# A change to a kernel

A Trainium2 kernel in Tile for eight cores. Each change is traced through the code before it is run; then its result is given, and at the end why.

## The inputs

From the reference program:

~~~python
D_MODEL = 1024
BATCH = 1
SEQ = 1024
DEPTH = 1
CHUNK = 64
Q_BLOCK = 128
PLE_DIM = 256
GDN_HEADS = 4
GDN_DK = 128
GDN_DV = 128
GDN_CONV = 4
MLA_HEADS = 4
MLA_NOPE = 128
MLA_ROPE = 64
MLA_V = 128
MLA_Q_LORA = 384
MLA_KV_LORA = 256
ROPE_THETA = 10000.0
D_FF = 2816
FFN_CONV = 3
ALPHA = (2.0 * DEPTH) ** 0.25
BETA = (8.0 * DEPTH) ** -0.25
NORM_EPS = 1e-6
GDN_QK = GDN_HEADS * GDN_DK
GDN_VW = GDN_HEADS * GDN_DV
D_IN = 2 * GDN_QK + 2 * GDN_VW + 2 * GDN_HEADS + MLA_Q_LORA + MLA_KV_LORA + MLA_ROPE
D_MIX = GDN_VW + MLA_HEADS * MLA_V
kernel_name = "hybrid_gdn_mla_convffn_deepnorm"
_drawn_inputs = setup_float32
def setup_float32(seed: int = 0) -> dict:
    key = jax.random.key(0)
    ks = jax.random.split(key, 24)
    f32 = jnp.float32
    L = DEPTH
    def nrm(k, shape, scale):
        return jax.random.normal(k, shape, f32) * scale
    dt = jnp.exp(jax.random.uniform(ks[5], (L, GDN_HEADS), f32, math.log(1e-3), math.log(1e-1)))
    return {
        "x": nrm(ks[0], (BATCH, SEQ, D_MODEL), 1.0),
        "p": nrm(ks[1], (L, BATCH, SEQ, PLE_DIM), 1.0),
        "w_in": nrm(ks[2], (L, D_MODEL, D_IN), D_MODEL ** -0.5),
        "gdn_conv_w": nrm(ks[3], (L, GDN_CONV, 2 * GDN_QK + GDN_VW), GDN_CONV ** -0.5),
        "gdn_a_log": jnp.log(jax.random.uniform(ks[4], (L, GDN_HEADS), f32, 1.0, 16.0)),
        "gdn_dt_bias": dt + jnp.log(-jnp.expm1(-dt)),
        "gdn_norm_g": 1.0 + nrm(ks[6], (L, GDN_DV), 0.02),
        "mla_q_norm_g": 1.0 + nrm(ks[7], (L, MLA_Q_LORA), 0.02),
        "mla_w_q_up": nrm(ks[8], (L, MLA_Q_LORA, MLA_HEADS * (MLA_NOPE + MLA_ROPE)), MLA_Q_LORA ** -0.5),
        "mla_kv_norm_g": 1.0 + nrm(ks[9], (L, MLA_KV_LORA), 0.02),
        "mla_w_kv_up": nrm(ks[10], (L, MLA_KV_LORA, MLA_HEADS * (MLA_NOPE + MLA_V)), MLA_KV_LORA ** -0.5),
        "w_out": nrm(ks[11], (L, D_MIX, D_MODEL), BETA * D_MIX ** -0.5),
        "ln1_g": 1.0 + nrm(ks[12], (L, D_MODEL), 0.02),
        "ln1_b": nrm(ks[13], (L, D_MODEL), 0.02),
        "ffn_w_up": nrm(ks[14], (L, D_MODEL, 2 * D_FF), D_MODEL ** -0.5),
        "ffn_conv_w": nrm(ks[15], (L, FFN_CONV, 2 * D_FF), FFN_CONV ** -0.5),
        "ffn_conv_b": nrm(ks[16], (L, 2 * D_FF), 0.01),
        "ffn_w_down": nrm(ks[17], (L, D_FF, D_MODEL), BETA * D_FF ** -0.5),
        "ple_w_gate": nrm(ks[18], (L, D_MODEL, D_MODEL), D_MODEL ** -0.5),
        "ple_b_gate": nrm(ks[19], (L, D_MODEL), 0.01),
        "ple_w_proj": nrm(ks[20], (L, PLE_DIM, D_MODEL), BETA * PLE_DIM ** -0.5),
        "ln2_g": 1.0 + nrm(ks[21], (L, D_MODEL), 0.02),
        "ln2_b": nrm(ks[22], (L, D_MODEL), 0.02),
    }
def setup_float32(seed=0):
    import zlib
    import numpy as np
    out = dict(_drawn_inputs(seed))
    spreads = {}
    factors = {'gdn_a_log': 2.87,
     'gdn_norm_g': 39.16,
     'mla_q_norm_g': 8.0,
     'mla_kv_norm_g': 8.0,
     'ln1_g': 2.844,
     'ln1_b': 2.722,
     'ffn_conv_b': 8.0,
     'ple_b_gate': 200.0,
     'ln2_g': 20.707,
     'ln2_b': 21.331}
    for name, (base, spread) in spreads.items():
        noise = np.random.default_rng([zlib.crc32(name.encode()), seed]).standard_normal(out[name].shape)
        drawn = base * np.exp(spread * noise) if base else spread * noise
        out[name] = __import__('jax').numpy.asarray(drawn.astype(out[name].dtype))
    for name, factor in factors.items():
        out[name] = (out[name] * factor).astype(out[name].dtype)
    return out
def setup_inputs():
    return {k: jnp.asarray(v).astype(jnp.bfloat16) for k, v in setup_float32(0).items()}
~~~

## The kernel

This version passes the check below. Parts that the changes do not touch are left out, as marked.

~~~python
import ml_dtypes
import numpy as np
import concourse.bass as bass
from concourse import mybir
from concourse.libnrt import PhysicalAddress, get_dma_mask_from_physical, logical_to_physical_core_id
F32 = mybir.dt.float32
BF = mybir.dt.bfloat16
ALU = mybir.AluOpType
ACT = mybir.ActivationFunctionType
AX = mybir.AxisListType
RG = [list(range(8))]
ALPHA = 2.0**0.25
EPS = 1e-6
# ... lines 14 to 21 left out
def _tables():
# ... lines 23 to 29 left out
    mats.append((blk(8) & (s < t)) * 1.0)
    for n in (8, 16, 32, 64):
        mats.append((blk(2 * n) & (t // n % 2 == 0) & (s // n % 2 == 1)) * -1.0)
    constb = _bf(np.concatenate(mats, 1))
    inv = 10000.0 ** (-np.arange(0, 64, 2, dtype=np.float64) / 64)
    ang = np.arange(1024)[:, None] * inv[None, :]
    cos, sin = np.cos(ang), np.sin(ang)
# ... lines 37 to 43 stand in the diff
        for r in range(2):
            mk[c, r] = np.where(key_chunk <= 2 * c + r, 0.0, -BIG)
    ind = np.zeros((2, 4, 128))
    ind[0, :, :64] = 1
    ind[1, :, 64:] = 1
    sel = np.zeros((8, 128, 9))
# ... lines 50 to 56 left out
        self.pool, self.at, self.end = pool, base, end
    def tile(self, shape, dtype, name, bufs=1):
        n = 4 if dtype == F32 else 2
        for d in shape[1:]:
            n *= d
        n = (n + 31) // 32 * 32
        off = self.at
        self.at += n * bufs
        assert self.at <= self.end, (name, self.at, self.end)
        return self.pool.tile(shape, dtype, name=name, offset=off, bufs=bufs), off
def kernel(tc, ins, outs):
    nc = tc.nc
    V, S, G, T = nc.vector, nc.scalar, nc.gpsimd, nc.tensor
    ins = {k: v[tuple(slice(None) for _ in v.shape)] for k, v in ins.items()}
    I = {k: v[0] for k, v in ins.items()}
    pid = nc.sync.partition_id()
    constb_h, ropet_h, ropef_h, mk_h, ind_h, sel_h = [nc.inline_tensor(a, name=f"tbl{i}") for i, a in enumerate(_tables())]
# ... lines 74 to 77 left out
    def mm(out, l, r, start, stop, **kw):
        return T.matmul(out, l, r, start=start, stop=stop, **kw)
    def bc(ap, axis, n):
        a = ap.unsqueeze(axis)
        sh = list(a.shape)
        sh[axis] = n
        return a.to_broadcast(sh)
    nosync = mybir.DependencyInfo(mybir.DependencyClass.NoSync, mybir.DependencyReason.DATA)
    def after(inst, prev):
        tc.add_manual_dep(inst.ins, prev.ins.name, nosync, reason="activation table order")
        return inst
    def last_send():
        return next(i.name for i in reversed(nc.cur_bb.bb.instructions) if type(i).__name__.startswith("InstRemoteDMABroadcast"))
    flat = lambda t: t[:].rearrange("p a b -> p (a b)")
    bulk = []
    def ld(dst, src, behind=None):
        i = nc.sync.dma_start(out=dst, in_=src)
        if behind is not None:
            tc.add_manual_dep(i.ins, behind, sync_dep, reason="leave the queue to the exchange")
        if len(bulk) >= 3:
            tc.add_manual_dep(i.ins, bulk[-3], sync_dep, reason="keep the queue short ahead of the exchanges")
        bulk.append(i.ins.name)
    with tc.sbuf_pool(name="sb", bufs=1) as pool, tc.psum_pool(name="psA", bufs=4) as psA, tc.psum_pool(
        name="psB", bufs=1
    ) as psB:
        def bankA():
            return psA.tile([128, 512], F32, name="bankA")
        def bankB():
            return psB.tile([128, 512], F32, name="bankB", bufs=4, offset=0)
# ... lines 107 to 115 left out
        RA = _Region(pool, oA, oB)
        A = lambda shape, dt, name: RA.tile(shape, dt, name)[0]
        x_t = A([128, 1024], BF, "x_t")
        cb = A([128, 9, 128], BF, "cb")
        sel = A([128, 9], F32, "sel")
        colsE = A([128, 48], F32, "colsE")
        colsF = A([128, 22], F32, "colsF")
        colsL = A([128, 176], F32, "colsL")
        bgate = A([1, 1024], BF, "bgate")
        pp = A([128, 1024], BF, "pp")
# ... lines 126 to 133 stand in the diff
        WUP = [128, 8, 2, 256]
        w_out = at([128, 8, 1024], BF, "w_out", oB)
        w_pg = at([128, 8, 1024], BF, "w_pg", oB + 16 * KB)
        wup, wdn = [None] * 11, [None] * 11
        for j in range(2):
            wup[j] = at(WUP, BF, f"wup{j}", oC + j * 8 * KB)
        w_k = at([128, 8, 512], BF, "w_k", oD)
        w_ab = at([128, 8, 704], BF, "w_ab", oD + 8192)
        w_v = at([128, 8, 512], BF, "w_v", oD + 19584)
        w_q = at([128, 8, 512], BF, "w_q", oD + 27776)
        w_z = at([128, 8, 512], BF, "w_z", oD + 35968)
        def load_wup(j, off=None, behind=None):
            if off is not None:
                wup[j] = at(WUP, BF, f"wup{j}", off)
            for g in range(2):
                c0 = g * 2816 + j * 256
                ld(wup[j][:, :, g, :], I["ffn_w_up"][:, c0 : c0 + 256].rearrange("(k p) n -> p k n", p=128), behind)
        def load_wdn(j, behind=None):
            wdn[j] = at([128, 2, 1024], BF, f"wdn{j}", oE + (j + (j > 4)) * 4 * KB)
            ld(wdn[j][:], I["ffn_w_down"][j * 256 : (j + 1) * 256, :].rearrange("(k p) n -> p k n", p=128), behind)
        eG1, eG2, eM, eC = oE, oE + 31 * KB, oE + 54 * KB, oE + 86 * KB
        R1, R2, RM, RC = (
# ... lines 156 to 160 left out
        G1 = lambda shape, dt, name, bufs=1: R1.tile(shape, dt, name, bufs)[0]
        G2 = lambda shape, dt, name, bufs=1: R2.tile(shape, dt, name, bufs)[0]
        M = lambda shape, dt, name, bufs=1: RM.tile(shape, dt, name, bufs)[0]
        C = lambda shape, dt, name, bufs=1: RC.tile(shape, dt, name, bufs)[0]
        Q4 = [128, 4, 128]
# ... lines 166 to 172 stand in the diff
        pT = C([128, 12, 131], BF, "pT")
        xT = C([128, 8, 131], BF, "xT")
        halo, oHalo = RM.tile([3, 1024], BF, "halo")
        def load_win(tl, a, b, t0=0):
            ld(tl[:, :, t0 : t0 + b - a], I["w_in"][:, a:b].rearrange("(k p) n -> p k n", p=128))
        rowsE = M([48, 128], BF, "rowsE")
        rowsF = M([22, 128], BF, "rowsF")
# ... lines 180 to 183 left out
        qr = M([66, 4, 128], BF, "qr")
# ... lines 185 to 198 left out
        load_win(w_q, 0, 512)
        G.dma_start(out=ad[:, 0, :], in_=ins["gdn_a_log"].to_broadcast([128, 4]))
        G.dma_start(out=ad[:, 1, :], in_=ins["gdn_dt_bias"].to_broadcast([128, 4]))
        G.dma_start(out=rowsF[0:3, :], in_=ins["mla_q_norm_g"].rearrange("o (c f) -> (o c) f", f=128))
        G.dma_start(out=rowsF[3:5, :], in_=ins["mla_kv_norm_g"].rearrange("o (c f) -> (o c) f", f=128))
        G.dma_start(out=rowsF[5:6, :], in_=ins["gdn_norm_g"])
        G.dma_start(out=rowsF[6:14, :], in_=ins["ln1_g"].rearrange("o (c f) -> (o c) f", f=128))
# ... lines 206 to 217 stand in the diff
        def load_w_out(h, behind=None):
            ld(w_out[:, 4 * h : 4 * h + 4, :], I["w_out"][512 * h : 512 * h + 512, :].rearrange("(k p) n -> p k n", p=128), behind)
        def load_w_pg(h, behind=None):
            ld(w_pg[:, 4 * h : 4 * h + 4, :], I["ple_w_gate"][512 * h : 512 * h + 512, :].rearrange("(k p) n -> p k n", p=128), behind)
# ... lines 222 to 256 left out
        f512 = lambda name: pool.tile([128, 512], F32, name=name, tag="f512", offset=oF, bufs=3)
        oF = eG1 + 25 * KB
        def proj(base, wt, bank, grp, st):
            if grp[0] == 0:
                st["ps"] = bank()
            elif grp[0] == 3:
                st["ps"] = bank()
            ps = st["ps"]
            for d in grp:
                n = d % 3
                for k in range(8):
                    mm(ps[:, n * 131 : (n + 1) * 131], wt[:, k, d * 128 : (d + 1) * 128], xT[:, k, :], k == 0, k == 7)
            if grp[-1] == 2:
                V.tensor_copy(pT[:, base : base + 3, :].rearrange("p a b -> p (a b)"), ps[:, 0:393])
            if grp[-1] == 3:
                S.copy(pT[:, base + 3, :], ps[:, 0:131])
        def conv(base, bank, grp, st):
            if grp[0] == 0:
                st["cv"] = bank()
            cv = st["cv"]
# ... lines 277 to 288 stand in the diff
        for k in range(8):
            mm(ps_ab[:, 0:8], xT[:, k, 3:131], w_b8[:, k, :], k == 0, k == 7)
        ab = G1([128, 8], F32, "ab")
        V.tensor_tensor(ab[:, 0:4], ps_ab[:, 0:4], ad[:, 1, :], ALU.add)
# ... lines 293 to 303 left out
        sb = G1([128, 4], F32, "sb")
# ... lines 305 to 329 left out
        i_set6 = after(S.preload_act_table_set("natural_log_exp_and_others"), i_silu)
# ... lines 331 to 346 left out
        V.tensor_tensor(ksb[:], ps_sb[:], flat(kT), ALU.mult)
        kp = G2(Q4, BF, "kp")
        V.tensor_tensor(flat(kp), ksb[:], rk[:], ALU.mult)
        Eq = G2(Q4, BF, "Eq")
        for h in range(4):
            after(S.activation(Eq[:, h, :], ps_rq[:, h * 128 : (h + 1) * 128], ACT.Exp, bias=ngc[:, h : h + 1]), i_set6)
        ex = G2([128, 12], F32, "ex")
# ... lines 354 to 360 stand in the diff
            T.transpose(tbe[:, h, :], Eq[:, h, :], ident)
        El8 = G1(Q4, BF, "El8")
        V.tensor_tensor(El8[:], tbe[:, 0:4, :], bc(cb[:, 4, :], 1, 4), ALU.mult)
        proj(8, w_v, bankB, (3,), sv)
        kvs = M([128, 640], BF, "kvs")
        G.memset(kvs[:, 512:640], 0.0)
        st = M([128, 8], F32, "st")
        kvf = M([128, 320], F32, "kvf")
# ... lines 369 to 375 stand in the diff
            if a == 0:
                pst[nm] = bankB()
            for k in range(a, b):
                mm(pst[nm][:, 0 : c1 - c0], xT[:, k, 3:131], w_ab[:, k, c0:c1], k == 0, k == 7)
        def f_kv():
            f_lat("kv", 6, 8, 384, 704)
# ... lines 382 to 389 stand in the diff
            G.tensor_tensor(rt[:, 1, :], kvf[:, 288:320], sin_, ALU.mult)
            G.tensor_tensor(rt[:, 2, :], kvf[:, 256:288], sin_, ALU.mult)
            G.tensor_tensor(rt[:, 3, :], kvf[:, 288:320], cos_, ALU.mult)
            G.tensor_tensor(kr[:, 0:32], rt[:, 0, :], rt[:, 1, :], ALU.subtract)
            G.tensor_tensor(kr[:, 32:64], rt[:, 2, :], rt[:, 3, :], ALU.add)
# ... lines 395 to 412 left out
        rhsu, oRhsu = R2.tile([128, 4, 256], BF, "rhsu")
        kdq = G2([128, 4, 256], BF, "kdq")
        vT = G2(Q4, BF, "vT")
        qT = G2(Q4, BF, "qT")
        base = G2([128, 4, 256], BF, "base")
        egr, oEgr = R2.tile(Q4, BF, "egr")
        qsq = G2(Q4, BF, "qsq")
        rq = G2([128, 4], F32, "rq")
        ptT = M([128, 2, 128], BF, "ptT")
        def f_tbk():
# ... lines 423 to 427 left out
        def f_r0():
            ps_r0 = bankA()
            for h in range(4):
                o = ps_r0[:, h * 128 : (h + 1) * 128]
                mm(o, gB[:, 0, h, :], Uinc, True, False)
                mm(o, gB[:, 1, h, :], Uinc, False, True)
            S.activation(flat(egr), ps_r0[:], ACT.Exp)
        G.tensor_tensor(base[:, :, 0:128], bc(ident, 1, 4), bc(ex[:, 4:8], 2, 128), ALU.mult)
        def f_tbv():
# ... lines 437 to 443 stand in the diff
                mm(ps_qk[:, h * 128 : (h + 1) * 128], kp[:, h, :], qT[:, h, :], True, True)
            V.tensor_tensor(kdq[:, :, 128:256], ps_qk[:].rearrange("p (a b) -> p a b", b=128), Eq[:], ALU.mult)
        def f_qn():
# ... lines 447 to 471 stand in the diff
            V.tensor_tensor(cqT[:], tbq[:, 0:3, :], bc(colsF[:, 0:3], 2, 128), ALU.mult)
        def f_wkT():
            tbw = tbankB()
            for h in range(4):
                for l in range(2):
                    T.transpose(tbw[:, h * 2 + l, :], w_kv[:, l, h * 256 : h * 256 + 128], ident)
            S.copy(wkT[:], tbw[:])
        def f_qnope():
            ps = bankB()
            for h in range(4):
                for k in range(3):
                    mm(ps[:, h * 128 : (h + 1) * 128], w_qu[:, k, h * 192 : h * 192 + 128], cqT[:, k, :], k == 0, k == 2)
# ... lines 484 to 497 stand in the diff
                mm(ps[:, h * 128 : (h + 1) * 128], wkT[:, h * 2 + l, :], qn[:, h, :], True, True)
            S.activation(qa[:, l].rearrange("p a b -> p (a b)"), ps[:], ACT.Copy, scale=colsF[:, 3 + l : 4 + l])
        ps_zt = {}
        def f_z(a, b):
            if a == 0:
                ps_zt["z"] = bankA()
            for k in range(a, b):
                mm(ps_zt["z"][:], xT[:, k, 3:131], w_z[:, k, :], k == 0, k == 7)
        def f_pp(n):
            if n == 0:
                tb = tbankA()
                for k in range(2):
                    T.transpose(tb[:, k, :], p_t[:, k * 128 : (k + 1) * 128], ident)
                V.tensor_copy(ptT[:], tb[:, 0:2, :])
                return
            ps = bankA()
            for k in range(2):
                mm(ps[:], ptT[:, k, :], w_pp[:, k, (n - 1) * 512 : n * 512], k == 0, k == 1)
            S.copy(pp[:, (n - 1) * 512 : n * 512], ps[:])
# ... lines 517 to 523 stand in the diff
            f_qk()
        fills = [
            (960, lambda: f_lat("kv", 0, 3, 384, 704)),
            (960, lambda: f_lat("kv", 3, 6, 384, 704)),
# ... lines 528 to 553 stand in the diff
            while fills and owed[0] >= fills[0][0] // 2:
                c, fn = fills.pop(0)
                owed[0] -= c
                fn()
            if not fills:
                owed[0] = 0
        P2 = [128, 2, 128]
        fillt(1900)
        ps_g = [bankA(), bankA()]
        for h in range(4):
            mm(ps_g[h // 2][:, (h % 2) * 128 : (h % 2 + 1) * 128], kp[:, h, :], kp[:, h, :], True, True)
        fillt(1000)
        GT = G1(Q4, BF, "GT")
        CT = [G1(Q4, BF, f"CT{l}") for l in range(4)]
        oXX = R1.at
        R1.at += 2 * 2 * 1024
        oY = R1.at
        R1.at += 2 * 4 * 512
        oNN = R1.at
        R1.at += 2 * 2 * 1024 + 2 * 512
        assert R1.at <= oF, (R1.at - eG1)
# ... lines 575 to 611 left out
        for p in range(2):
            ps = bankA()
            for d in range(2):
                mm(rg(ps, 0, d), NN[p][:, 1, d, :], NN[p][:, 0, d, :], True, True)
# ... lines 616 to 622 stand in the diff
                mm(ps[:, d * 128 : (d + 1) * 128], W2[p][:, 1, d, :], W2[p][:, 0, d, :], True, True)
# ... lines 624 to 633 stand in the diff
        def blk1(ap, n, odd):
            return ap.rearrange("p (m e n) -> p m e n", e=2, n=n)[:, :, odd, :]
        for l in range(4):
            n = 8 << l
            pair = lambda t: t.rearrange("p (h m n) -> p h m n", h=2, n=n)
            for p in range(2):
                ps = bankA()
# ... lines 641 to 647 stand in the diff
                    X = XX[p][:, kind]
                    o = ps[:, kind * 128 : kind * 128 + 128]
                    if p:
                        mm(o, ident, blocks(X, n, kind), True, False)
# ... lines 652 to 657 left out
                for kind in ((0, 1) if l < 3 else (1,)):
                    X = blocks(XX[p][:, kind], n, kind)
                    o = pair(ps[:, kind * 128 : kind * 128 + 128])
                    if p == 0:
# ... lines 662 to 668 stand in the diff
        uu = G2(Q4, BF, "uu")
        gz = G2(Q4, BF, "gz")
        for p in range(2):
            ps = bankA()
# ... lines 673 to 693 left out
        AB, oAB = R2.tile([128, 8, 192], BF, "AB")
        with tc.collective(replica_groups=RG, shared_outs=[AB[:]], sems=1) as c2:
            (r2,) = c2.sems
            c2.remote_dma_broadcast_einops(AB[:], snd[:], remote_sem=r2, rearrange="R p S f -> S p R f")
            t2 = last_send()
            c2.wait_inc(r2, 16, acquire=[AB[:]])
# ... lines 700 to 708 stand in the diff
        Sin = G2([128, 8, 64], BF, "Sin")
        PTP = at([128, 6144], BF, "PTP", oDiag)
        PT = PTP[:, 0:4096].rearrange("p (b a c) -> p b a c", a=8, c=128)
        mx = M([128, 4, 4], F32, "mx")
        Ps = [PTP[:, 4096:5120], PTP[:, 5120:6144]]
        for n, o in ((2, oRhsu), (3, oAB)):
            Ps.append(at([128, 1024], BF, f"P{n}", o)[:] if n == 2 else None)
        xsc, xtr, xol = {}, {}, {}
        def scan(n):
            ps = bankA()
            mm(ps[:, 0:64], AB[:, n, 0:128], Sall[:, n, :], True, True)
            return lambda: V.tensor_tensor(Sall[:, n + 1, :], ps[:, 0:64], AB[:, n, 128:192], ALU.add)
        def scores(h):
            sc = xsc[h] = psB.tile([128, 1024], F32, name=f"sc{h % 2}", offset=(h % 2) * 4096)
            for n in range(2):
                o = sc[:, n * 512 : (n + 1) * 512]
                for l in range(2):
                    mm(o, qa[:, l, h, :], KV[:, n * 4 : n * 4 + 4, 256 + l * 128 : 384 + l * 128], l == 0, False)
                mm(o, qr[:, h, :], KR[:, n * 512 : (n + 1) * 512], False, True)
# ... lines 728 to 730 left out
        def sexp(h):
            S.activation(Ps[h], xsc[h][:], ACT.Exp, bias=mx[:, h, 1:2], scale=SC, accum_out=mx[:, h, 2:3])
        def snorm(h):
            V.reciprocal(mx[:, h, 3:4], mx[:, h, 2:3])
            V.tensor_scalar(Ps[h], Ps[h], mx[:, h, 3:4], None, ALU.mult)
        def trans(h):
            tb = xtr[h] = tbankA()
            for r in range(8):
                T.transpose(tb[:, r, :], Ps[h][:, r * 128 : (r + 1) * 128], ident)
        def tcopy(h, eng):
            eng(PT[:, h], xtr[h][:])
        def olat(h):
            ps = xol[h] = bankA()
            for l in range(2):
                for r in range(8):
                    mm(ps[:, l * 128 : (l + 1) * 128], KV[:, r, l * 128 : (l + 1) * 128], PT[:, h, r, :], r == 0, r == 7)
        def oscale(h):
            V.tensor_tensor(
                ol[:, h], xol[h][:, 0:256].rearrange("p (a b) -> p a b", b=128), bc(colsF[:, 3:5], 2, 128), ALU.mult
            )
        def wvup(h):
            ps = bankA()
            for l in range(2):
                mm(ps[:, 0:128], w_kv[:, l, h * 256 + 128 : h * 256 + 256], ol[:, h, l, :], l == 0, l == 1)
            S.copy(catT[:, 4 + h, :], ps[:, 0:128])
        V.tensor_copy(KR[0:64, :].rearrange("p (r f) -> p r f", f=128), KV[0:64, :, 512:640])
# ... lines 757 to 787 stand in the diff
            t3 = last_send()
# ... lines 789 to 825 stand in the diff
            load_wdn(j)
        ps_o = bankA()
        for h in range(4):
            mm(ps_o[:, h * 128 : (h + 1) * 128], kdq[:, h, 128:256], uu[:, h, :], h == 0, False, skip_group_check=True)
        for h in range(4):
            mm(
                ps_o[:, h * 128 : (h + 1) * 128],
                CTt[:, h, :],
                Sin[:, 2 * h : 2 * h + 2, :].rearrange("p a b -> p (a b)"),
                False,
# ... lines 836 to 876 stand in the diff
        mid.__exit__(None, None, None)
        lnbc = at([128, 2, 1024], BF, "lnbc", oE + 20 * KB)
        for n, nm in ((0, "g"), (1, "b")):
            nc.sync.dma_start(out=lnbc[:, n, :], in_=ins["ln1_" + nm].to_broadcast([128, 1024]))
        load_wup(4, oD + 27776)
        load_wdn(2)
        RL = _Region(pool, oE + 48 * KB, eC)
        L = lambda shape, dt, name, bufs=1: RL.tile(shape, dt, name, bufs)[0]
# ... lines 885 to 891 stand in the diff
            V.bn_stats(bs[:, n, :], y1[:, sl])
        f_pp(0)
        f_pp(1)
        f_pp(2)
        warm = bankA()
        for _ in range(5):
# ... lines 898 to 905 stand in the diff
            V.tensor_scalar(xh[:, sl], y1[:, sl], mv[:, 0:1], mv[:, 3:4], ALU.subtract, ALU.mult)
        hW = L([128, 8, 130], BF, "hW")
        tbs = [tbankA(), tbankA()]
        for k in range(8):
            T.transpose(tbs[k // 4][:, k % 4, :], xh[:, k * 128 : (k + 1) * 128], ident)
        for k in (0, 4, 1, 5, 2, 6, 3, 7):
            src = tbs[k // 4][:, k % 4, :]
            if k < 4:
# ... lines 914 to 920 stand in the diff
        with tc.collective(replica_groups=RG, shared_outs=[hr[:]], sems=1) as c4:
            (r4,) = c4.sems
# ... lines 923 to 929 stand in the diff
        load_wup(6, oD + 8192)
        load_wdn(6)
        load_wup(7, eC)
# ... lines 933 to 941 stand in the diff
        hh = L([128, 1024], F32, "hh")
        base2 = hh
        th_ = L([128, 1024], F32, "th_")
        i_hh = G.tensor_tensor(hh[:], xh[:], lnbc[:, 0, :], ALU.mult)
        tc.add_manual_dep(i_hh.ins, t4, nosync, reason="the halo goes first")
        G.tensor_tensor(hh[:], hh[:], lnbc[:, 1, :], ALU.add)
        for n in range(2):
            sl = slice(n * 512, (n + 1) * 512)
            ps = bankA()
# ... lines 951 to 963 stand in the diff
        RL.at = oSg + 768
        def cw(tap, tl):
# ... lines 966 to 976 left out
        for q_, i in enumerate(order):
            ps = bankA()
            us = [pool.tile([128, 128], F32, name=f"u{g_}", bufs=3, offset=oU + g_ * 1536) for g_ in range(2)]
            ubs = [pool.tile([128, 128], BF, name=f"ub{g_}", bufs=3, offset=oUb + g_ * 768) for g_ in range(2)]
# ... lines 981 to 989 left out
            for g_ in range(2):
                tl = g_ * 22 + i
                o = ps[:, g_ * 130 : (g_ + 1) * 130]
                S.activation(us[g_][:], o[:, 2:130], ACT.Identity, scale=cw(2, tl), bias=cbias(tl))
# ... lines 994 to 1000 stand in the diff
                if q_ < 7:
                    down(q_ - 3, 512, 1024)
            if q_ in (5, 8):
                n = (q_ - 5) // 3
                sl = slice(n * 512, (n + 1) * 512)
                after(G.tensor_scalar(th_[:, sl], th_[:, sl], 0.5, 0.5, ALU.mult, ALU.add), i_at)
                G.tensor_tensor(th_[:, sl], th_[:, sl], pp[:, sl], ALU.mult)
            if q_ in (12, 14):
                n = (q_ - 12) // 2
                sl = slice(n * 512, (n + 1) * 512)
# ... lines 1011 to 1022 left out
        y2 = at([128, 1024], F32, "y2", oY1)
        bs2 = L([128, 4, 6], F32, "bs2")
        V.tensor_tensor(y2[:, 0:512], pd[0][:], base2[:, 0:512], ALU.add)
        for n in range(4):
            sl = slice(n * 256, (n + 1) * 256)
            if n > 1:
                V.tensor_tensor(y2[:, sl], pd[1][:, (n - 2) * 256 : (n - 1) * 256], base2[:, sl], ALU.add)
# ... lines 1030 to 1036 stand in the diff
        for n in range(4):
            sl = slice(n * 256, (n + 1) * 256)
            V.scalar_tensor_tensor(y2[:, sl], y2[:, sl], mv[:, 0:1], lnbc2[:, 0, sl], ALU.subtract, ALU.mult)
            V.scalar_tensor_tensor(fins[n][:], y2[:, sl], mv[:, 3:4], lnbc2[:, 1, sl], ALU.mult, ALU.add)
        with tc.collective(replica_groups=RG, shared_outs=[e[:] for e in evs], sems=4) as c5:
            for arm in tc.SwitchCoreId([mybir.EngineType.Pool, mybir.EngineType.SP], n=256):
# ... lines 1043 to 1046 left out
                for n in range(4):
                    c5.remote_dma(
# ... lines 1049 to 1051 left out
                        pid=to.pnc,
# ... lines 1053 to 1059 left out
~~~

## The check

Each version is built for the chip and then run in the instruction-level simulator with its race detector on. The run must end, and the outputs must be finite and agree with the reference within bounds. A version can fail by a data race, a semaphore race, a deadlock, NaN or inf, wrong values, a read of memory that it has not written, or a refusal by the build. The simulator fills memory that was never written with NaN and refuses most reads of bytes that still belong to an earlier tile. Tile gives a tile its slot at its first write; tiles of one tag take their slots in the order in which the code first writes them, while other ready work may be reordered; a deadlock over slots is found when the kernel is built.

## Change 1, to the kernel above

~~~diff
--- before.py
+++ after.py
@@ -37,7 +37,7 @@
     ropet = np.concatenate([cos, sin], 1).astype(np.float32)
     ct = np.concatenate([cos, cos], 1).T.reshape(64, 8, 128).transpose(1, 0, 2)
     st = np.concatenate([-sin, sin], 1).T.reshape(64, 8, 128).transpose(1, 0, 2)
-    ropef = np.stack([ct, st], 2).reshape(8 * 64, 2 * 128).astype(np.float32)
+    ropef = np.concatenate([ct, st], 1).reshape(8 * 128, 128).astype(np.float32)
     key_chunk = np.arange(1024) // 64
     mk = np.zeros((8, 2, 1024))
     for c in range(8):
@@ -126,8 +126,8 @@
         catT = A([128, 8, 128], BF, "catT")
         ones = A([128, 128], BF, "ones")
         eps_c = A([128, 1], F32, "eps_c")
-        mhalf = A([128, 1], F32, "mhalf")
-        hl128 = A([128, 1], F32, "hl128")
+        mhalf = A([128, 4], F32, "mhalf")
+        fold = A([128, 64], BF, "fold")
         ident = cb[:, 0, :]
         Uinc = cb[:, 1, :]
         at = lambda shape, dt, name, off: pool.tile(shape, dt, name=name, offset=off)
@@ -166,7 +166,6 @@
         V.memset(ones[:], 1.0)
         V.memset(eps_c[:], EPS)
         V.memset(mhalf[:], -0.5)
-        V.memset(hl128[:], float(-0.5 * np.log(128.0)))
         i_set6a = S.preload_act_table_set("natural_log_exp_and_others")
         diag_, oDiag = RC.tile([128, 6144], BF, "diag")
         diag = diag_[:].rearrange("p (i j c) -> p i j c", j=4, c=128)
@@ -206,12 +205,12 @@
         G.dma_start(out=rowsF[14:22, :], in_=ins["ln1_b"].rearrange("o (c f) -> (o c) f", f=128))
         w_qu = M([128, 3, 768], BF, "w_qu")
         w_kv = M([128, 2, 1024], BF, "w_kv")
-        p_t = M([128, 256], BF, "p_t")
+        p_t = G2([128, 256], BF, "p_t")
         w_pp, oPP = RM.tile([128, 2, 1024], BF, "w_pp")
-        ropef = M([64, 2, 128], F32, "ropef")
+        ropef = M([128, 128], F32, "ropef")
         ld(w_qu[:], I["mla_w_q_up"].rearrange("(k p) n -> p k n", p=128))
         ld(w_kv[:], I["mla_w_kv_up"].rearrange("(k p) n -> p k n", p=128))
-        nc.sync.dma_start(out=ropef[:], in_=ropef_h[bass.ds(pid * 64, 64), :].rearrange("p (a b) -> p a b", b=128))
+        nc.sync.dma_start(out=ropef[:], in_=ropef_h[bass.ds(pid * 128, 128), :])
         load_win(w_z, 1536, 2048)
         nc.sync.dma_start(out=p_t[:], in_=I["p"][0])
         ld(w_pp[:], I["ple_w_proj"].rearrange("(k p) n -> p k n", p=128))
@@ -277,12 +276,10 @@
             for d in grp:
                 for j in range(4):
                     mm(cv[:, d * 128 : (d + 1) * 128], diag[:, base + d, j, :], pT[:, base + d, j : j + 128], j == 0, j == 3)
-        def silu_into(dst, src):
-            e1, l1 = f512("e1"), f512("l1")
-            S.activation(e1[:], src, ACT.Exp, scale=-1.0)
-            S.activation(l1[:], e1[:], ACT.Ln, bias=1.0)
-            S.activation(e1[:], l1[:], ACT.Exp, scale=-1.0)
-            V.tensor_tensor(dst, src, e1[:], ALU.mult)
+        def silu2_into(dst, src):
+            t = f512("t")
+            after(S.activation(t[:], src, ACT.Tanh, scale=0.5), i_set0)
+            V.scalar_tensor_tensor(dst, t[:], 1.0, src, ALU.add, ALU.mult)
         kT = G1(Q4, BF, "kT")
         sk, sv, sq_ = {}, {}, {}
         ps_ab = bankB()
@@ -354,7 +351,11 @@
         kdl = G1([128, 4], F32, "kdl")
         V.tensor_tensor(kdl[:], cc[:, 4:8], cc[:, 0:4], ALU.subtract)
         after(S.activation(ex[:, 0:8], cc[:], ACT.Exp), i_set6)
-        after(S.activation(ex[:, 8:12], kdl[:], ACT.Exp), i_set6)
+        i_ex = after(S.activation(ex[:, 8:12], kdl[:], ACT.Exp), i_set6)
+        i_set0 = after(S.preload_act_table_set("exp_and_others"), i_ex)
+        sbh = G2([128, 4], F32, "sbh")
+        V.tensor_scalar(sbh[:], sb[:], 0.5, None, ALU.mult)
+        V.tensor_tensor(fold[:], ident[:, 0:64], ident[:, 64:128], ALU.add)
         proj(8, w_v, bankB, (1, 2), sv)
         tbe = tbankA()
         for h in range(4):
@@ -369,7 +370,7 @@
         junk = M([128, 384], BF, "junk")
         rt = M([128, 4, 32], F32, "rt")
         kr = M([128, 64], BF, "kr")
-        abq = M([128, 384], F32, "abq")
+        abq, oAbq = RM.tile([128, 384], F32, "abq")
         KV = at([128, 8, 640], BF, "KV", oD + 8192)
         pst = {}
         def f_lat(nm, a, b, c0, c1):
@@ -382,8 +383,8 @@
             ps_kv = pst["kv"]
             V.tensor_copy(kvf[:, 256:320], ps_kv[:, 256:320])
             S.activation(junk[:, 0:256], ps_kv[:, 0:256], ACT.Square, accum_out=st[:, 0:1])
-            S.activation(st[:, 1:2], st[:, 0:1], ACT.Ln, scale=1.0 / 256, bias=eps_c[:])
-            S.activation(st[:, 2:3], st[:, 1:2], ACT.Exp, scale=-0.5)
+            G.tensor_scalar(st[:, 1:2], st[:, 0:1], 1.0 / 256, EPS, ALU.mult, ALU.add)
+            G.tensor_tensor(st[:, 2:3], st[:, 1:2], mhalf[:, 0:1], ALU.pow)
             V.tensor_scalar(kvs[:, 0:256], ps_kv[:, 0:256], st[:, 2:3], None, ALU.mult)
             cos_, sin_ = ropet[:, 0:32], ropet[:, 32:64]
             G.tensor_tensor(rt[:, 0, :], kvf[:, 256:288], cos_, ALU.mult)
@@ -437,7 +438,7 @@
             tbv = tbankB()
             for h in range(4):
                 T.transpose(tbv[:, h, :], vT[:, h, :], ident)
-            V.tensor_tensor(rhsu[:, :, 128:256], tbv[:, 0:4, :], bc(sb[:], 2, 128), ALU.mult)
+            V.tensor_tensor(rhsu[:, :, 128:256], tbv[:, 0:4, :], bc(sbh[:], 2, 128), ALU.mult)
         def f_qk():
             ps_qk = bankA()
             for h in range(4):
@@ -447,25 +448,26 @@
             ps_qn = bankA()
             for h in range(4):
                 mm(ps_qn[:, h : h + 1], qsq[:, h, :], ones[:, 0:1], True, True)
-            S.activation(rq[:], ps_qn[:, 0:4], ACT.Ln, bias=eps_c[:])
-            S.activation(rq[:], rq[:], ACT.Exp, scale=-0.5, bias=hl128[:])
+            V.tensor_scalar(rq[:], ps_qn[:, 0:4], 4.0 * EPS, 128.0, ALU.add, ALU.mult)
+            G.tensor_tensor(rq[:], rq[:], mhalf[:], ALU.pow)
         cqh, oCqh = RM.tile([128, 384], BF, "cqh")
         cqT = M([128, 3, 128], BF, "cqT")
-        wqs = M([128, 3, 4, 64], BF, "wqs")
+        wqs = M([128, 3, 4, 128], BF, "wqs")
         wkT = at([128, 8, 128], BF, "wkT", oHalo)
         qn = A(Q4, BF, "qn")
-        rr = [None, None]
+        rr = at(Q4, BF, "rr", oAbq)
         qa, oQA = RM.tile([128, 2, 4, 128], BF, "qa")
         mq = {}
         def f_cqT():
             S.activation(junk[:, 0:384], abq[:], ACT.Square, accum_out=st[:, 3:4])
-            S.activation(st[:, 4:5], st[:, 3:4], ACT.Ln, scale=1.0 / 384, bias=eps_c[:])
-            S.activation(st[:, 5:6], st[:, 4:5], ACT.Exp, scale=-0.5)
+            G.tensor_scalar(st[:, 4:5], st[:, 3:4], 1.0 / 384, EPS, ALU.mult, ALU.add)
+            G.tensor_tensor(st[:, 5:6], st[:, 4:5], mhalf[:, 0:1], ALU.pow)
             V.tensor_scalar(cqh[:], abq[:], st[:, 5:6], None, ALU.mult)
             wv = w_qu[:].rearrange("p k (h f) -> p k h f", f=192)
             for k in range(3):
-                G.tensor_copy(wqs[:, k, :, 0:32], wv[:, k, :, 160:192])
-                G.tensor_copy(wqs[:, k, :, 32:64], wv[:, k, :, 128:160])
+                G.tensor_copy(wqs[:, k, :, 0:64], wv[:, k, :, 128:192])
+                G.tensor_copy(wqs[:, k, :, 64:96], wv[:, k, :, 160:192])
+                G.tensor_copy(wqs[:, k, :, 96:128], wv[:, k, :, 128:160])
             tbq = tbankB()
             for k in range(3):
                 T.transpose(tbq[:, k, :], cqh[:, k * 128 : (k + 1) * 128], ident)
@@ -484,14 +486,14 @@
             S.copy(flat(qn), ps[:])
         def f_qrope(i):
             ps = bankA()
-            for h in range(4):
-                for k in range(3):
-                    l = w_qu[:, k, h * 192 + 128 : h * 192 + 192] if i == 0 else wqs[:, k, h, :]
-                    mm(ps[0:64, h * 128 : (h + 1) * 128], l, cqT[:, k, :], k == 0, k == 2)
-            rr[i] = f512(f"rr{i}")[0:64, :].rearrange("p (a b) -> p a b", b=128)
-            V.tensor_tensor(rr[i], ps[0:64, :].rearrange("p (a b) -> p a b", b=128), bc(ropef[:, i, :], 1, 4), ALU.mult)
-            if i == 1:
-                V.tensor_tensor(qr[0:64], rr[0], rr[1], ALU.add)
+            if i == 0:
+                for h in range(4):
+                    for k in range(3):
+                        mm(ps[:, h * 128 : (h + 1) * 128], wqs[:, k, h, :], cqT[:, k, :], k == 0, k == 2)
+                V.tensor_tensor(rr[:], ps[:].rearrange("p (a b) -> p a b", b=128), bc(ropef[:], 1, 4), ALU.mult)
+            else:
+                mm(ps[0:64, :], fold[:], flat(rr), True, True)
+                S.copy(qr[0:64].rearrange("p a b -> p (a b)"), ps[0:64, :])
         def f_qa(l):
             ps = bankA()
             for h in range(4):
@@ -517,7 +519,7 @@
         def f_conv(base, g, st_, dst=None, bank=bankB):
             conv(base, bank, g, st_)
             if dst is not None:
-                silu_into(flat(dst), st_["cv"][:])
+                silu2_into(flat(dst), st_["cv"][:])
         def f_qdone():
             V.tensor_tensor(base[:, :, 128:256], qT[:], egr[:], ALU.mult)
             S.activation(flat(qsq), flat(qT), ACT.Square)
@@ -528,26 +530,36 @@
             (640, f_kv),
             (1024, lambda: f_conv(8, (0, 1), sv)),
             (1024, lambda: f_conv(8, (2, 3), sv, vT)),
-            (1048, lambda: proj(0, w_q, bankB, (0,), sq_)),
-            (1048, lambda: proj(0, w_q, bankB, (1,), sq_)),
-            (1048, lambda: proj(0, w_q, bankB, (2,), sq_)),
-            (1048, lambda: proj(0, w_q, bankB, (3,), sq_)),
             (1152, lambda: f_lat("cq", 0, 3, 0, 384)),
             (1152, lambda: f_lat("cq", 3, 6, 0, 384)),
             (800, f_cq),
+            (512, f_tbk),
             (384, f_tbl),
-            (512, f_tbk),
-            (1024, lambda: f_conv(0, (0, 1), sq_)),
-            (1024, lambda: f_conv(0, (2, 3), sq_, qT)),
+            (384, f_cqT),
             (512, f_tbv),
-            (384, f_cqT),
             (1024, f_wkT),
             (1536, f_qnope),
             (1536, lambda: f_qrope(0)),
-            (1536, lambda: f_qrope(1)),
-            (512, lambda: f_qa(0)),
-            (512, lambda: f_qa(1)),
+            (1024, lambda: f_qa(0)),
+            (512, lambda: f_qrope(1)),
+            (1024, lambda: f_qa(1)),
+            (1048, lambda: proj(0, w_q, bankA, (0,), sq_)),
+            (1048, lambda: proj(0, w_q, bankA, (1,), sq_)),
+            (1048, lambda: proj(0, w_q, bankA, (2,), sq_)),
+            (1048, lambda: proj(0, w_q, bankA, (3,), sq_)),
+            (1024, lambda: f_conv(0, (0, 1), sq_, None, bankA)),
+            (1024, lambda: f_conv(0, (2, 3), sq_, qT, bankA)),
+            (1024, f_r0),
+            (1024, lambda: f_z(0, 2)),
+            (1024, lambda: f_z(2, 4)),
+            (1024, lambda: f_z(4, 6)),
+            (1024, lambda: f_z(6, 8)),
         ]
+        early = len(fills) - 18
+        def piece(n=1):
+            for _ in range(n):
+                if fills:
+                    fills.pop(0)[1]()
         owed = [0]
         def fillt(cols):
             owed[0] += cols
@@ -616,7 +628,7 @@
                 mm(rg(ps, 1, d), NN[p][:, 0, d, :], NN[p][:, 1, d, :], True, True)
             W2[p] = at([128, 2, 2, 128], BF, f"W2{p}", oNN + 2048 + p * 1024)
             cp(p, f4(W2[p]), ps[:])
-            fillt(1200)
+            fillt(900)
         for p in range(2):
             ps = bankA()
             for d in range(2):
@@ -624,10 +636,10 @@
             W4[p] = at(P2, BF, f"W4{p}", oNN + 4096 + p * 512)
             cp(p, flat(W4[p]), ps[:, 0:256])
             XX[p] = apply(p, XX[p], lambda d: W2[p][:, 0, d, :])
-        fillt(1200)
+        fillt(900)
         for p in range(2):
             XX[p] = apply(p, XX[p], lambda d: W4[p][:, d, :])
-        fillt(1200)
+        fillt(900)
         def blocks(ap, n, odd):
             v = ap.rearrange("p h (m e n) -> p h m e n", e=2, n=n)
             return v[:, :, :, odd, :]
@@ -641,7 +653,7 @@
                 for d in range(2):
                     mm(ps[:, d * 64 : (d + 1) * 64], CT[l][:, 2 * p + d, :], blk1(XX[p][:, 0, d, :], n, 0), True, True)
                 cp(p, blocks(Y[p][l][:], n, 0), pair(ps[:, 0:128]))
-            fillt(800)
+            fillt(600)
             for p in range(2):
                 ps = bankA()
                 for kind in ((0, 1) if l < 3 else (1,)):
@@ -662,7 +674,7 @@
                         V.tensor_tensor(X, o, X, ALU.add)
                     else:
                         S.copy(X, o)
-            fillt(1200)
+            fillt(900)
         while any(fn is f_tbv for _, fn in fills):
             fills.pop(0)[1]()
         wn = G2(Q4, BF, "wn")
@@ -700,9 +712,8 @@
         load_w_out(1, t2)
         load_w_pg(0, t2)
         load_w_pg(1, t2)
-        load_wup(0, None, t2)
-        while fills:
-            fills.pop(0)[1]()
+        while len(fills) > early:
+            piece()
         mid = tc.manual_schedule(engines={mybir.EngineType.DVE, mybir.EngineType.Activation})
         mid.__enter__()
         Sall = G2([128, 8, 64], BF, "Sall")
@@ -757,31 +768,27 @@
         G.memset(Sall[:, 0, :], 0.0)
         V.tensor_copy(Sall[:, 1, :], AB[:, 0, 128:192])
         scores(0)
-        add = scan(1)
         smax(0)
-        add()
-        f_z(0, 3)
-        add = scan(2)
+        scores(1)
         sexp(0)
-        add()
-        scores(1)
-        add = scan(3)
-        add()
         smax(1)
-        f_r0()
+        V.tensor_copy(Sall[:, 1, :], AB[:, 0, 128:192])
         snorm(0)
-        add = scan(4)
-        add()
-        sexp(1)
-        trans(0)
-        f_z(3, 6)
-        add = scan(5)
-        add()
-        tcopy(0, S.copy)
-        snorm(1)
-        scores(2)
-        add = scan(6)
-        add()
+        for n in range(1, 7):
+            add = scan(n)
+            if n == 1:
+                sexp(1)
+            if n == 3:
+                trans(0)
+            elif n == 5:
+                trans(1)
+            else:
+                piece()
+            add()
+            if n == 2:
+                snorm(1)
+            if n == 3:
+                tcopy(0, S.copy)
         with tc.collective(replica_groups=RG, shared_outs=[Sin[:]], sems=1) as c3:
             (r3,) = c3.sems
             c3.remote_dma_broadcast_einops(Sin[:], Sall[:], remote_sem=r3, rearrange="R p S f -> S p R f")
@@ -789,37 +796,42 @@
             c3.wait_inc(r3, 16, acquire=[Sin[:]])
         Ps[3] = at([128, 1024], BF, "P3", oAB)[:]
         ol = at([128, 4, 2, 128], BF, "ol", oCqh)
-        trans(1)
-        V.tensor_tensor(base[:, :, 128:256], qT[:], egr[:], ALU.mult)
+        scores(2)
+        tcopy(1, V.tensor_copy)
+        olat(0)
         smax(2)
-        S.activation(flat(qsq), flat(qT), ACT.Square)
+        piece(2)
         sexp(2)
-        f_z(6, 8)
-        olat(0)
-        tcopy(1, V.tensor_copy)
-        f_qk()
         scores(3)
         oscale(0)
-        ez, lz = f512("ez"), f512("lz")
-        S.activation(ez[:], ps_zt["z"][:], ACT.Exp, scale=-1.0)
+        piece(2)
         smax(3)
-        S.activation(lz[:], ez[:], ACT.Ln, bias=1.0)
+        snorm(2)
+        olat(1)
+        sexp(3)
+        piece(2)
+        oscale(1)
+        while fills:
+            piece()
+        trans(2)
+        V.tensor_tensor(base[:, :, 128:256], qT[:], egr[:], ALU.mult)
+        snorm(3)
+        tcopy(2, V.tensor_copy)
+        S.activation(flat(qsq), flat(qT), ACT.Square)
+        silu2_into(flat(gz), ps_zt["z"][:])
+        f_qk()
+        trans(3)
         f_qn()
-        sexp(3)
-        olat(1)
-        snorm(2)
-        S.activation(ez[:], lz[:], ACT.Exp, scale=-1.0)
         psc = bankA()
         for h in range(4):
             o = psc[:, h * 128 : (h + 1) * 128]
             mm(o, ident, base[:, h, 128:256], True, False)
             mm(o, wn[:, h, :], kdq[:, h, 128:256], False, True)
         S.copy(flat(CTt), psc[:])
-        oscale(1)
-        V.tensor_tensor(flat(gz), ps_zt["z"][:], ez[:], ALU.mult)
-        trans(2)
-        snorm(3)
-        load_wup(1, None, t3)
+        wvup(0)
+        olat(2)
+        load_wup(0, None, t3)
+        load_wup(1)
         load_wup(2, oD)
         load_wup(3, oD + 19584)
         for j in range(2):
@@ -836,41 +848,37 @@
                 h == 3,
                 skip_group_check=True,
             )
-        tcopy(2, V.tensor_copy)
+        tcopy(3, V.tensor_copy)
         osq = f512("osq")
         S.activation(osq[:], ps_o[:], ACT.Square)
-        trans(3)
-        wvup(0)
+        oscale(2)
+        wvup(1)
+        olat(3)
         so = G2([128, 4, 4], F32, "so")
         V.tensor_tensor(so[:, 1, :], rq[:], rq[:], ALU.mult)
         V.tensor_reduce(so[:, 0, :], osq[:].rearrange("p (a b) -> p a b", b=128), AX.X, ALU.add)
         V.tensor_tensor(so[:, 0, :], so[:, 0, :], so[:, 1, :], ALU.mult)
-        S.activation(so[:, 1, :], so[:, 0, :], ACT.Ln, scale=1.0 / 128, bias=eps_c[:])
-        S.activation(so[:, 2, :], so[:, 1, :], ACT.Exp, scale=-0.5)
-        tcopy(3, S.copy)
-        olat(2)
-        wvup(1)
-        V.tensor_tensor(so[:, 3, :], so[:, 2, :], rq[:], ALU.mult)
+        V.tensor_scalar(so[:, 1, :], so[:, 0, :], 1.0 / 128, EPS, ALU.mult, ALU.add)
+        G.tensor_tensor(so[:, 2, :], so[:, 1, :], mhalf[:], ALU.pow)
+        wvup(2)
+        oscale(3)
+        V.scalar_tensor_tensor(so[:, 3, :], so[:, 2, :], 0.5, rq[:], ALU.mult, ALU.mult)
         og = G2(Q4, BF, "og")
         for h in range(4):
             V.scalar_tensor_tensor(
                 og[:, h, :], ps_o[:, h * 128 : (h + 1) * 128], so[:, 3, h : h + 1], gz[:, h, :], ALU.mult, ALU.mult
             )
-        oscale(2)
-        olat(3)
+        wvup(3)
         tbo = tbankA()
         for h in range(4):
             T.transpose(tbo[:, h, :], og[:, h, :], ident)
-        oscale(3)
         V.tensor_scalar(catT[:, 0:4, :], tbo[:, 0:4, :], colsF[:, 5:6], None, ALU.mult)
         pm = [bankA(), bankA()]
         def mix(ks):
             for n in range(2):
                 for k in ks:
-                    mm(pm[n][:], catT[:, k, :], w_out[:, k, n * 512 : (n + 1) * 512], k == 0, k == 7, skip_group_check=True)
-        wvup(2)
-        mix(range(0, 6))
-        wvup(3)
+                    mm(pm[n][:], catT[:, k, :], w_out[:, k, n * 512 : (n + 1) * 512], k == 4, k == 3, skip_group_check=True)
+        mix(range(4, 8))
         tb = tbankB()
         for n in range(2):
             T.transpose(tb[:, n, 0:88], rowsL[:, n, :], cb[0:88, 0, 0:88])
@@ -885,7 +893,7 @@
         y1, oY1 = RL.tile([128, 1024], F32, "y1")
         bs = L([128, 2, 6], F32, "bs")
         mv = L([128, 4], F32, "mv")
-        mix((6, 7))
+        mix(range(0, 4))
         for n in range(2):
             sl = slice(n * 512, (n + 1) * 512)
             V.scalar_tensor_tensor(y1[:, sl], x_t[:, sl], ALPHA, pm[n][:], ALU.mult, ALU.add)
@@ -898,8 +906,8 @@
             mm(warm[:], ident, w_out[:, 0, 0:512], True, True)
         V.tensor_copy(colsL[:].rearrange("p (a b) -> p a b", b=88), tb[:, 0:2, 0:88])
         V.bn_aggr(mv[:, 0:2], bs[:].rearrange("p a b -> p (a b)"))
-        S.activation(mv[:, 2:3], mv[:, 1:2], ACT.Ln, bias=eps_c[:])
-        S.activation(mv[:, 3:4], mv[:, 2:3], ACT.Exp, scale=-0.5)
+        G.tensor_tensor(mv[:, 2:3], mv[:, 1:2], eps_c[:], ALU.add)
+        G.tensor_tensor(mv[:, 3:4], mv[:, 2:3], mhalf[:, 0:1], ALU.pow)
         xh = L([128, 1024], BF, "xh")
         for n in range(2):
             sl = slice(n * 512, (n + 1) * 512)
@@ -914,7 +922,6 @@
                 V.tensor_scalar(hW[:, k, 2:130], src, colsF[:, 6 + k : 7 + k], colsF[:, 14 + k : 15 + k], ALU.mult, ALU.add)
             else:
                 i_ln1 = S.activation(hW[:, k, 2:130], src, ACT.Identity, scale=colsF[:, 6 + k : 7 + k], bias=colsF[:, 14 + k : 15 + k])
-        i_set18b = after(S.preload_act_table_set("silu_and_others"), i_ln1)
         hs = L([128, 8, 2], BF, "hs")
         V.tensor_copy(hs[:], hW[:, :, 128:130])
         hr = L([128, 8, 16], BF, "hr")
@@ -923,7 +930,10 @@
             c4.remote_dma_broadcast_einops(hr[:], hs[:].rearrange("p a b -> p (a b)"), remote_sem=r4, repeat="R p f -> S p R f")
             t4 = last_send()
             c4.wait_inc(r4, 16, acquire=[hr[:]])
-        load_wdn(3, t4)
+        lnbc2 = L([128, 2, 1024], BF, "lnbc2")
+        hm = L([128, 8, 16], F32, "hm")
+        i_hm = V.tensor_tensor(hm[:], hr[:], bc(sel[:, 0:8], 2, 16), ALU.mult)
+        load_wdn(3, i_hm.ins.name)
         load_wdn(4)
         load_wup(5, oD + 35968)
         load_wdn(5)
@@ -933,9 +943,6 @@
         load_wdn(7)
         load_wup(8, eC + 8 * KB)
         load_wdn(8)
-        lnbc2 = L([128, 2, 1024], BF, "lnbc2")
-        hm = L([128, 8, 16], F32, "hm")
-        V.tensor_tensor(hm[:], hr[:], bc(sel[:, 0:8], 2, 16), ALU.mult)
         hx = L([128, 16], F32, "hx")
         V.tensor_reduce(hx[:], hm[:].rearrange("p r f -> p f r"), AX.X, ALU.add)
         i_halo = V.tensor_copy(hW[:, :, 0:2], hx[:].rearrange("p (a b) -> p a b", b=2))
@@ -951,13 +958,14 @@
             for k in range(8):
                 mm(ps[:], hW[:, k, 2:130], w_pg[:, k, sl], k == 0, False)
             mm(ps[:], ones[0:1, :], bgate[:, sl], False, True)
-            after(S.activation(th_[:, sl], ps[:], ACT.Tanh, scale=0.5), i_set18b)
+            i_th = S.activation(th_[:, sl], ps[:], ACT.Tanh, scale=0.5)
         load_wup(9, oB)
         load_wup(10, oB + 8 * KB)
         load_wdn(9)
         load_wdn(10)
         for n, nm in ((0, "g"), (1, "b")):
-            nc.sync.dma_start(out=lnbc2[:, n, :], in_=ins["ln2_" + nm].to_broadcast([128, 1024]))
+            ld(lnbc2[:, n, :], ins["ln2_" + nm].to_broadcast([128, 1024]))
+        i_set18b = after(S.preload_act_table_set("silu_and_others"), i_th)
         aT = L([128, 22, 128], BF, "aT")
         pd = [bankB(), bankB()]
         oU, oUb, oSg = RL.at, RL.at + 3072, RL.at + 3072 + 1536
@@ -994,7 +1002,7 @@
                 V.scalar_tensor_tensor(us[g_][:], o[:, 1:129], cw(1, tl), us[g_][:], ALU.mult, ALU.add)
                 i_ub = V.scalar_tensor_tensor(ubs[g_][:], o[:, 0:128], cw(0, tl), us[g_][:], ALU.mult, ALU.add)
             sg = pool.tile([128, 128], BF, name="sg", bufs=3, offset=oSg)
-            i_sl = S.activation(sg[:], ubs[0][:], ACT.Silu)
+            after(S.activation(sg[:], ubs[0][:], ACT.Silu), i_set18b)
             i_at = G.tensor_tensor(aT[:, i, :], sg[:], ubs[1][:], ALU.mult)
             if q_ >= 3:
                 down(q_ - 3, 0, 512)
@@ -1030,7 +1038,7 @@
             V.bn_stats(bs2[:, n, :], y2[:, sl])
         V.bn_aggr(mv[:, 0:2], bs2[:].rearrange("p a b -> p (a b)"))
         G.tensor_tensor(mv[:, 2:3], mv[:, 1:2], eps_c[:], ALU.add)
-        G.tensor_tensor(mv[:, 3:4], mv[:, 2:3], mhalf[:], ALU.pow)
+        G.tensor_tensor(mv[:, 3:4], mv[:, 2:3], mhalf[:, 0:1], ALU.pow)
         orow = outs[0][0].rearrange("(r p) n -> p r n", p=128)
         evs = [at([128, 8, 256], BF, f"every{n}", oD + n * 4 * KB) for n in range(4)]
         fins = [L([128, 256], BF, f"fin{n}") for n in range(4)]
~~~

### Trace

1. Hunks in order.
 - Table: `ropef` becomes 8 blocks of [128,128].
 - Region A: `mhalf` [128,4], `fold` [128,64] BF, `hl128` and its memset gone.
 - `p_t` moves to G2. `ropef` is [128,128], with a matching DMA.
 - `silu2_into` gives twice silu through Tanh, one `f512` tile.
 - `i_set0`, `sbh`, `fold` are written; `abq` exposes its offset.
 - The kv, q and cq norms move from Ln/Exp to pow on GpSimd.
 - `wqs` doubles; `rr` sits at `oAbq`; `f_qrope` is one product plus a fold.
 - `fills` is reordered: q projection and q convolution now near the end, on `bankA`, then `f_r0` and `f_z`. `early` and `piece` are new; `fillt` amounts shrink.
 - The drain before `mid` stops at `early`; `mid` interleaves `piece()` calls with the scan and the attention heads.
 - Output norm, `mix` order, LN1 norm, table loads, `hm` placement, `ln2` loads, Silu order, `mhalf[:, 0:1]`.

2. Rope table. `ct` and `st` are each (8,64,128). Concatenated on axis 1 they give (8,128,128), reshaped to 1024 x 128. `bass.ds(pid * 128, 128)` reads rows 0..127 for core 0 and 896..1023 for core 7, in bounds. `wqs` columns 0:64 hold features 128:192 and 64:128 hold the swapped halves, so `ps` has 128 partitions matching cos over sin. `fold[p,m]` is 1 where p = m or p = m + 64, and `mm(ps[0:64, :], fold[:], flat(rr), ...)` adds the halves over 512 columns, one bank. Arithmetic holds.

3. Factors of two. q: `(4s + 4 EPS) * 128` to the power -0.5 is half the old factor, cancelling 2q. v: `bc(sbh[:], 2, 128)` halves it. z: `0.5` in `so[:, 3, :]` cancels 2·gz. `scalar_tensor_tensor(dst, t[:], 1.0, src, ...)` has one PSUM input, within the limit of one that the Trainium skill's PSUM page sets. The GpSimd pow operands are all SBUF; `rq` leaves PSUM through `V.tensor_scalar` first. These close.

4. `rr` at `oAbq`: 1024 bytes inside the 1536 of `abq`. `abq` is last read by `f_cqT`, entry 11 of `fills`; `rr` is first written by `f_qrope(0)`, entry 15. Closed by list order.

5. Space. M changes by -512 (`p_t`), -512 (`ropef`), +1536 (`wqs`). G2 gains 512 + 32. Region A gains 96. Many tiles of these regions are in lines left out, so totals cannot be formed. `p_t` is read by `f_pp(0)`, before `load_wdn(6)`, whose bytes oE+28K to oE+32K may touch the start of G2; code order covers that.

6. How many fills remain at `mid`? The list counts 2 + 1 (`f_kv`) + 2 (v conv) + 3 (cq) = 8, then tbk, tbl, cqT, tbv, wkT, qnope, qrope0, qa0, qrope1, qa1 = 18, then 4 proj, 2 conv, `f_r0`, 4 `f_z` = 29. `early` = 11. The drain `while len(fills) > early` leaves proj x4, conv x2, `f_r0`, `f_z` x4, unless `fillt` has eaten further. Costs through entry 18 sum to 16160; through the last q conv, 22400. Printed `fillt` calls give 1900 + 1000 + 2·900 + 900 + 900 + 4·(600 + 900) = 12500. Lines 575 to 611 are left out and might call it, but would need about 9400 more columns to reach the last conv. So on the printed lines the q projection and q convolution run inside `mid`.

7. Bank rotation inside `mid`: `proj(0,...)` takes a `bankA` tile at n=1 and holds it to the copy at n=4; `scan(4)` may need that slot under strict rotation. But slots come from a free pool, and each scan tile is freed by its `add()`. Likely no cycle here. From `trans(3)` to `tcopy(3)` the tiles are t3, qn, psc, wvup0, olat2, ps_o: six for four slots, but `tcopy(3)` needs only t3 and its VectorE predecessors, so that drains.

8. What do the moved q conv pieces read? `mm(cv..., diag[:, base + d, j, :], pT[:, base + d, j : j + 128], ...)`, with base 0, d 0..3. `diag` is a view of `diag_`, `RC.tile([128, 6144], BF, "diag")` at `oDiag`, 12288 bytes. Inside `mid` stands `PTP = at([128, 6144], BF, "PTP", oDiag)`: the same 12288 bytes. Its first write is `sexp(0)`, because `Ps[0]` is `PTP[:, 4096:5120]`. Formerly the whole list was drained before `mid`, so every convolution preceded that write. Now `sexp(0)` comes ahead of both conv pieces.

9. Might the touched bytes differ? Conv 0 reads diag i = 0..3, columns 0 to 2047, and `sexp(0)` writes 4096 to 5119. The slot is the tile's, however: `PTP` takes its bytes at its first write, and that needs `diag` released, which depends on all accessors of `diag`, the q convolutions included. Disjoint columns do not help; `tcopy(0)` would also write columns 0 to 1023, exactly diag i = 0 and 1, before the convs.

10. Can the convolutions run first? ScalarE is in program order within `mid`. `sexp(0)` stands before the n=6 piece, `proj(0, w_q, bankA, (3,), sq_)`, which ends in `S.copy(pT[:, base + 3, :], ...)` on ScalarE. Conv piece (2,3) reads `pT[:, 3]`, so it needs that copy. The cycle: `sexp(0)` waits for the release of `diag`; the release waits for conv d=3; conv d=3 waits for the S.copy; the S.copy follows `sexp(0)` on ScalarE.
 A second cycle runs over VectorE: the copy to `pT[:, 0:3]` at n=4 follows `snorm(0)`, which reads the output of `sexp(0)`. Both pass through manually ordered engines.

11. Others, briefly. `ol` at `oCqh` covers cqh, cqT and the first 512 bytes of `wqs`, all last read by entry 17 of `fills` or earlier. `Ps[2]` at `oRhsu` and `Ps[3]` at `oAB` follow their readers. w_q at oD+27776 is replaced only by `load_wup(4, ...)` after `mid`. The second `V.tensor_copy(Sall[:, 1, :], ...)` rewrites the same values. `mix` starts at k=4 and stops at k=3, matching its two calls.

12. Weighing: the arithmetic holds and space is undecided on unseen lines. The cycle of step 10 holds on every schedule unless unseen `fillt` calls emptied the q pieces early. Forecast: the scheduler finds no slot for `PTP` ahead of the q convolution, and the build reports a deadlock.

Verdict before the run: it deadlocks (chance of passing: 6 in 100).

### Result

The version deadlocked.

~~~text
concourse.bass_interp.DeadlockException: Deadlock detected!
Tile PTP_880 (needed by I-902, InstActivation from kernel.py::743) is waiting for a slot of tag 'offset=194688 bytes=12288 bufs=1 align_bytes=32' of pool 'sb' (bufs=1); all of that tag's slots are held by diag_131.
Tile wdn0_1168 (needed by I-1169, InstDMACopy from kernel.py::94) is waiting for a slot of tag 'offset=106624 bytes=4096 bufs=1 align_bytes=32' of pool 'sb' (bufs=1); live tiles on the bytes of that tag's free slots: gB_352.
If the tiles on a line above must be live at the same time, raise bufs= for their tag or give some of them another tag.
If tiles on the same bytes must be live at the same time, give one of them other bytes, for example with offset= or a larger ring window.
Core 0, ins I-906, InstReciprocal from kernel.py::745 deadlocked waiting for instruction I-902, InstActivation from kernel.py::743 to complete in instruction I-906
Core 0, ins I-907, InstTensorScalarPtr from kernel.py::746 deadlocked waiting for instruction I-906, InstReciprocal from kernel.py::745 to complete in instruction I-907
Core 0, ins I-907, InstTensorScalarPtr from kernel.py::746 deadlocked waiting for instruction I-902, InstActivation from kernel.py::743 to complete in instruction I-907
Core 0, ins I-910, InstActivation from kernel.py::743 deadlocked waiting for instruction I-902, InstActivation from kernel.py::743 to start in instruction I-910
Core 0, ins I-920, InstTensorTensor from kernel.py::731 deadlocked waiting for instruction I-907, InstTensorScalarPtr from kernel.py::746 to start in instruction I-920
Core 0, ins I-922, InstMatmult from kernel.py::79 deadlocked waiting for instruction I-920, InstTensorTensor from kernel.py::731 to complete in instruction I-922
Core 0, ins I-923, InstMatmult from kernel.py::79 deadlocked waiting for instruction I-922, InstMatmult from kernel.py::79 to start in instruction I-923
[cut]
~~~

## Trying a fix

Steps 8 to 10 found it: PTP_880 waits at offset 194688 on diag_131, and I-902 is sexp(0), the activation of line 743. The repair must finish all 24 entries through the last q convolution before mid; the deciding line is early. wdn0_1168 on gB_352 is only downstream.

~~~diff
--- before.py
+++ after.py
@@ -556,5 +556,5 @@
             (1024, lambda: f_z(6, 8)),
         ]
-        early = len(fills) - 18
+        early = len(fills) - 24
         def piece(n=1):
             for _ in range(n):
~~~

With 29 entries, early becomes 5, so only f_r0 and four f_z pieces enter mid, and none reads diag. f_r0 at n=1 releases gB before load_wdn(0). The piece calls and the final while take all five. The z bank stays held, yet at most three bankA tiles seem live together. Left-out table users and values that the deadlock hid remain the risk; passing is likelier than not. Chance of passing: 77 in 100.

The patched version passed the check.

The run confirms the cause and the patch, which cures the fault; it was not run on a chip. "The repair must finish all 24 entries" is too strong: the convolutions need only come before `sexp(0)`, and the message also offers other bytes for one of the two tiles, where there is room. Of the five entries left, the four calls in the scan and the first `piece(2)` take all, so the final `while fills:` finds none. It gives up running the q projection and convolution inside `mid`; no run tested single hunks.

## Why change 1 failed

The deciding rule is that a tile takes its slot at its first write and gives it up only after all its accessors, whichever columns they touch. It comes from the stated behaviour of Tile, and the message bears it out. Two things protected these lines before the change: the old order of `fills`, in which both q convolutions stood ahead of `f_tbv`, so `fillt` or the loop `while any(fn is f_tbv for _, fn in fills):` had popped them ahead of `mid`, before the first write of `PTP`; and the loop `while fills:`, which drained the whole list ahead of `mid`.

On a chip. The build stops while the instructions are being ordered, so no program exists and nothing reaches a chip.

The trace in hindsight. The forecast of the trace was right. Step 10 decided it, on step 8's finding that `PTP` and `diag` share a slot. The counts hold on recounting: 29 entries with `early` 11, costs 16160 and 22400, and a printed `fillt` total of 12500. Step 6 left open whether unseen `fillt` calls had emptied the q pieces; the holder `diag_131` settles that they had not. Steps 5 and 11 rest partly on left-out lines, but the patched version keeps those placements and passes. The passing run also bears out steps 2 and 3 on the rope table and the factors of two, and step 7's reading of the banks from `trans(3)` to `tcopy(3)`. It does not test step 7 on the q projection inside `mid`, which the patch moved out. The trace did not foresee the `wdn0` line, which needed no repair of its own.

To carry over. When work is moved later, into or past a manually ordered block, list each tile it still reads and look for a new tile placed on the same bytes. If that tile's first write stands on an ordered engine ahead of an instruction whose result the moved reads need, the slot can never be freed.
